# A change to a kernel

A Trainium2 kernel in raw Bass. Each change is traced through the code before it is run; then its result is given, and at the end why.

## The inputs

From the reference program:

~~~python
D_MODEL = 1024
BATCH = 1
SEQ = 256
DEPTH = 2
GRID_W = 64
CTX_LEN = 256
HEAD_DIM = 64
NORM_EPS = 1e-6
POOL_WIDTH = D_MODEL // 4
POOL_WINDOWS = (2, 4, 8, 16)
POOL_GROUP = POOL_WIDTH // 4
GLA_WIDTH = D_MODEL // 4
GLA_DK = 64
GLA_DV = 64
GLA_HEADS = GLA_WIDTH // GLA_DV
GLA_GATE_RANK = 16
GLA_GATE_NORM = 16.0
GLA_CHUNK = 64
ATTN_WIDTH = D_MODEL // 2
ATTN_Q_HEADS = ATTN_WIDTH // HEAD_DIM
ATTN_KV_HEADS = ATTN_Q_HEADS // 4
ATTN_KV_WIDTH = ATTN_KV_HEADS * HEAD_DIM
Q_BLOCK = 128
ROPE_THETA = 10000.0
MLP_HIDDEN = 4 * D_MODEL
IN_SIZES = (POOL_WIDTH,
            GLA_HEADS * GLA_DK, GLA_HEADS * GLA_DK,
            GLA_WIDTH, GLA_WIDTH,
            GLA_GATE_RANK, GLA_GATE_RANK,
            ATTN_WIDTH, ATTN_KV_WIDTH, ATTN_KV_WIDTH)
IN_WIDTH = sum(IN_SIZES)
MIX_WIDTH = POOL_WIDTH + GLA_WIDTH + ATTN_WIDTH
N_MIXERS = 2
RMS_EPS = 1e-6
L2_EPS = 1e-6
GDN_HEADS = 8
GDN_DK = 128
GDN_DV = 128
GDN_CONV = 4
GDN_CHUNK = 64
N_DIL_GROUPS = 3
def setup_inputs(seed=0):
    out = dict(first_inputs(seed))
    for name, value in second_inputs(seed + 1).items():
        if name != "x":
            out[name + "_2"] = value
    return out
def setup_inputs(seed=0):
    import zlib
    import numpy as np
    out = dict(_drawn_inputs(seed))
    spreads = {}
    factors = {'g_mix': 2.881,
     'b_gate': 7.24,
     'g_gla': 7.588,
     'g_q': 8.0,
     'g_k': 8.0,
     'norm_mix_2': 4.828,
     'norm_ffn_2': 5.134,
     'gdn_norm_w_2': 8.0,
     'dil_q_norm_2': 23.267,
     'dil_k_norm_2': 21.939}
    for name, (base, spread) in spreads.items():
        noise = np.random.default_rng([zlib.crc32(name.encode()), seed]).standard_normal(out[name].shape)
        drawn = base * np.exp(spread * noise) if base else spread * noise
        out[name] = __import__('jax').numpy.asarray(drawn.astype(out[name].dtype))
    for name, factor in factors.items():
        out[name] = (out[name] * factor).astype(out[name].dtype)
    return out
~~~

## The kernel

This version passes the check below. Parts that the changes do not touch are left out, as marked.

~~~python
from contextlib import ExitStack
import numpy as np
import concourse.bass as bass
from concourse import mybir
F32 = mybir.dt.float32
F32R = mybir.dt.float32r
U8 = mybir.dt.uint8
ALU = mybir.AluOpType
ACT = mybir.ActivationFunctionType
AX = mybir.AxisListType
D = 1024
UW = 2080
# ... lines 13 to 31 left out
    def then_inc(self, signal, *keys):
        by = signal.up(keys)
        if self.ins is not None:
            self.ins.then_inc(signal.sem, by)
class Engine:
    def __init__(self):
        self.eng, self.held, self.j, self.cap, self.squared = None, {}, 0, 10 ** 9, None
    def begin(self, eng):
        self.eng, self.held, self.j, self.cap, self.squared = eng, {}, 0, 10 ** 9, None
    def wait_ge(self, signal, key):
        if self.eng is None:
            return
        v = signal.at[key]
        if self.held.get(signal, 0) < v:
            self.held[signal] = v
            self.eng.wait_ge(signal.sem, v)
    def matmul(self, o, l, r, start, stop):
        return Made(None if self.eng is None else self.eng.matmul(o, l, r, start=start, stop=stop))
# ... lines 50 to 53 left out
    def transpose(self, o, i, idn):
        return Made(None if self.eng is None else self.eng.transpose(o, i, idn))
    def act(self, o, i, f, **k):
        return Made(None if self.eng is None else self.eng.activation(o, i, f, **k))
    def copy(self, o, i):
        return Made(None if self.eng is None else self.eng.tensor_copy(o, i))
    def tt(self, o, a, b, op):
        return Made(None if self.eng is None else self.eng.tensor_tensor(o, a, b, op))
    def ts(self, o, a, s1, s2, op0, op1=None):
        if self.eng is None:
            return Made(None)
        if s2 is None:
            return Made(self.eng.tensor_scalar(o, a, s1, None, op0))
        return Made(self.eng.tensor_scalar(o, a, s1, s2, op0, op1))
    def stt(self, o, a, s, b, op0, op1):
        return Made(None if self.eng is None else self.eng.scalar_tensor_tensor(o, a, s, b, op0, op1))
    def reduce(self, o, i, op, **k):
        return Made(None if self.eng is None else self.eng.tensor_reduce(o, i, AX.X, op, **k))
# ... lines 72 to 75 left out
    def memset(self, o, v):
        return Made(None if self.eng is None else self.eng.memset(o, v))
    def dma(self, o, i):
        return Made(None if self.eng is None else self.eng.dma_start(o, i))
# ... lines 80 to 83 left out
        self.banks, self.n = banks, 0
# ... lines 85 to 89 left out
        self.aps, self.bank, self.before, self.had = aps, {}, {}, {}
# ... lines 91 to 95 left out
    def of(self, key):
        return self.aps[self.bank[key]]
class Tile:
    def __init__(self, i, j, name, idx, k0, nk, c0, n):
        self.i, self.j, self.name, self.idx, self.k0, self.nk, self.c0, self.n = i, j, name, idx, k0, nk, c0, n
    def of(self, ap):
        return ap[:, 0:self.nk * self.n].rearrange("p (k n) -> p k n", k=self.nk)
def weave(*streams):
    live = [[0.0, 1.0 / n, g] for g, n in streams]
    while live:
        x = min(live, key=lambda y: y[0])
        x[0] += x[1]
        if next(x[2], live) is live:
            live = [y for y in live if y is not x]
# ... lines 110 to 119 left out
def program(nc, T, out):
    ctx = ExitStack()
    with ctx:
# ... lines 123 to 136 left out
        CF = sb("CF", 2304)
# ... lines 138 to 147 left out
        R8 = sb("R8", 1536)
        SM = sb("SM", 1744)
        KZ = sb("KZ", 1024)
        banks = Banks([ctx.enter_context(nc.psum_tensor(f"ps{i}", [128, 512], F32))[:, :] for i in range(8)])
# ... lines 152 to 154 left out
        def cf(i, n=128):
            return CF[:, 128 * i:128 * i + n]
        IDN, TRIF, TRIB, SSUF, SPRE, ONE16, MSKT, MSKN = [cf(i) for i in range(8)]
        LM = CF[:, 1024:1920].rearrange("p (l n) -> p l n", l=7)
        ROPE = CF[:, 1920:2048].rearrange("p (t c r i) -> p t c r i", t=2, c=2, r=2)
        at = [0]
        def small(n):
            a = at[0]
            at[0] += n
            assert at[0] <= 1744
            return SM[:, a:a + n]
        NH = small(32)
# ... lines 167 to 173 stand in the diff
        GGLA = small(128).rearrange("p (l d) -> p l d", l=2)
        GNW = small(128)
        DQK = small(128).rearrange("p (a d) -> p a d", a=2)
        ALD = small(16)
        WP = small(256).rearrange("p (l a d) -> p l a d", l=2, a=2)
        ecol = small(8)
        HM = small(2)
        s_pj = [small(8) for _ in range(4)]
        s_at = [small(24) for _ in range(2)]
        s_tn = [small(2) for _ in range(4)]
        s_gl = [small(4) for _ in range(4)]
        s_l2 = [small(16) for _ in range(2)]
        s_dg = small(16)
        s_go = [small(4) for _ in range(4)]
# ... lines 188 to 203 stand in the diff
        pe_gemm = signal("gemm")
        act_mod, pe_mod, dve_mod = signal("mod_row"), signal("mod_turn"), signal("mod_col")
        act_tn, pool_tn, dve_tn, pe_tn = [signal(n) for n in ("norm_act", "norm_rstd", "norm_dve", "norm_turn")]
        act_pj, pool_pj, dve_pj, pe_pj = [signal(n) for n in ("feat_act", "feat_pool", "feat_dve", "feat_turn")]
# ... lines 208 to 225 left out
        tiles, split_tiles, tile_of = [], [], {}
        def use(name, idx, k0, nk, c0, n, split=True):
            key = (name, idx, k0, c0)
            if key not in tile_of:
# ... lines 230 to 237 left out
                tile_of[key] = t
            return tile_of[key]
        def load_weights():
            for t in tiles:
# ... lines 242 to 248 left out
                sp.dma(t.of(t.raw), src).then_inc(w_land[t.i % NRAW], t.i)
# ... lines 250 to 252 left out
        def act_splits(upto):
            while act.j <= min(upto, act.cap, len(split_tiles) - 1):
                t = split_tiles[act.j]
                for h, a, b in halves_of(t):
# ... lines 257 to 259 left out
                    act.act(t.hi[:, a:b], t.raw[:, a:b], ACT.Copy).then_inc(act_w, ("hi", t.i, h))
# ... lines 261 to 292 left out
        def act_rows(key, ws, tls, evac=None):
            for c, w in enumerate(ws):
                for ti in tls:
                    if ti == tls[0]:
                        act_splits(tile_of[w[0], w[1], w[2], w[4]].j + 1)
# ... lines 298 to 300 left out
        def dve_rows(key, ws, tls, evac=None):
            for c, w in enumerate(ws):
                for ti in tls:
                    if ti == tls[0]:
                        dve_splits(tile_of[w[0], w[1], w[2], w[4]].j + 1)
# ... lines 306 to 319 left out
        def pe_modulate(m):
            l, ch = chunks[m]
            b = banks.take(("mod", m), ring)
            wait_free(("mod", m))
            for k0 in (0, 4):
                t = use("w_mod", l, k0, 4, 512 * ch, 512, False)
# ... lines 326 to 347 stand in the diff
            dve.wait_ge(pe_mod, ("turn", m))
            b = banks.of(("modt", m))
            dve.copy(MODC[:, l, :, ch // 2, 4 * (ch % 2):4 * (ch % 2) + 4], b[:, 0:8].rearrange("p (k s) -> p s k", s=2)).then_inc(
                dve_mod, ("free", ("modt", m)), ("col", m))
# ... lines 352 to 355 left out
        def dve_modend(l, c0, c1):
            js = slice(c0 // 2, c1 // 2)
            dve.wait_ge(dve_mod, ("col", 12 * l + c1 - 1))
            dve.wait_ge(dve_c, "cols")
            for sq in range(2):
                dve.tt(MODC[:, l, sq, js], MODC[:, l, sq, js], BMv[:, l, js], ALU.add).then_inc(dve_mod, ("bias", l, c1))
            dve.wait_ge(dve_mod, ("bias", l, c1))
            for j in range(2):
                if c0 <= 6 * j + 2 < c1:
                    for sq in range(2):
                        dve.stt(GS[:, l, sq, j, :], MODC[:, l, sq, 3 * j + 1, :], 1.0, VCv[:, j, l, :], ALU.add, ALU.mult).then_inc(
                            dve_mod, ("gain", l, j))
        def pe_mods(ms):
            for m in ms:
                pe_modulate(m)
                yield
                pe_modturn(m)
                yield
        def act_mods(ms):
            for m in ms:
                act_modulate(m)
                yield
                yield
        def dve_mods(ms):
            for m in ms:
# ... lines 381 to 388 stand in the diff
            return GS[:, l, ti // 2, j, :], MODC[:, l, ti // 2, 3 * j, :], ("gain", l, j)
        def block(t, ti):
            wide = t in ("in0", "mlp0", "in1", "mlp1")
# ... lines 392 to 400 left out
        def pool_rstd(t, ti):
            s = s_tn[ti]
            pool.wait_ge(act_tn, ("sq", t, ti, 1))
            pool.tt(s[:, 0:1], s[:, 0:1], s[:, 1:2], ALU.add).then_inc(pool_tn, ("sum", t, ti))
            pool.wait_ge(pool_tn, ("sum", t, ti))
            pool.ts(s[:, 0:1], s[:, 0:1], 1.0 / D, EPS, ALU.mult, ALU.add).then_inc(pool_tn, ("mean", t, ti))
            pool.wait_ge(pool_tn, ("mean", t, ti))
            pool.tt(s[:, 0:1], s[:, 0:1], NH[:, 0:1], ALU.pow).then_inc(pool_tn, ("rstd", t, ti))
        def dve_norm(t, ti, had=None, row=None):
            dve.wait_ge(pool_tn, ("rstd", t, ti))
            if had is not None:
                dve.wait_ge(pe_tn, ("turn", t, had, 1))
                if row is None:
                    dve.wait_ge(dve_tn, ("lo", t, had, 1))
            xb, s = XNb[ti % 2], s_tn[ti][:, 0:1]
            if row is None:
                dve.ts(xb, XRt[:, ti, :], s, None, ALU.mult).then_inc(dve_tn, ("xn", t, ti))
            else:
                dve.stt(xb, XRt[:, ti, :], s, row, ALU.mult, ALU.mult).then_inc(dve_tn, ("xn", t, ti))
        def pe_norm(t, ti):
            xb = XNb[ti % 2]
            for h in range(2):
# ... lines 423 to 426 left out
                for i in range(4):
                    k = 4 * h + i
                    m = pe.transpose(b[:, 128 * i:128 * i + 128], xb[:, 128 * k:128 * k + 128], IDN)
                m.then_inc(pe_tn, ("turn", t, ti, h))
        def act_turned(t, ti, modulated):
            hi, _, cs = block(t, ti)
            xb = XNb[ti % 2]
            for h in range(2):
                ks = slice(4 * h, 4 * h + 4)
                b = banks.of(("tn", t, ti, h))
                act.wait_ge(pe_tn, ("turn", t, ti, h))
                if not modulated:
                    act.act(hi[:, ks, cs], h4(b), ACT.Copy).then_inc(act_tn, ("hi", t, ti, h))
# ... lines 440 to 450 left out
                act.act(hi[:, ks, cs], h4(xb[:, 512 * h:512 * h + 512]), ACT.Copy).then_inc(act_tn, ("hi", t, ti, h))
        def dve_turned(t, ti, modulated):
            hi, lo, cs = block(t, ti)
            xb = XNb[ti % 2]
            if modulated:
                g, sh, done = gain_of(t, ti)
                b = banks.of(("tn", t, ti, 1))
                dve.wait_ge(pe_tn, ("turn", t, ti, 1))
# ... lines 459 to 481 left out
        def small_loads():
# ... lines 483 to 493 left out
            yield DQK[:, 0, :], T["dil_q_norm_2"][0, :].partition_broadcast(128)
            yield DQK[:, 1, :], T["dil_k_norm_2"][0, :].partition_broadcast(128)
            yield ALD[:, 0:8], T["gdn_a_log_2"][0, :].partition_broadcast(128)
            yield ALD[:, 8:16], T["gdn_dt_bias_2"][0, :].partition_broadcast(128)
        def sp_start():
            sp.dma(CROW[0:1, :], T["c_ctx"].rearrange("(a n) -> a n", a=1)).then_inc(ld_c, "c_ctx")
            sp.dma(CROW[1:2, :], T["c"]).then_inc(ld_c, "c")
            sp.dma(CF[:, 0:128], T["cf"][:, 0:128]).then_inc(ld_id, "idn")
        def pe_start():
            b = banks.take("crow", ring)
            pe.wait_ge(act_c, "silu")
            pe.wait_ge(ld_id, "idn")
            for k in range(8):
                m = pe.transpose(b[:, 2 * k:2 * k + 2], CROW[:, 128 * k:128 * k + 128], IDN[0:2, 0:2])
            m.then_inc(pe_c, "crow")
            pe.wait_ge(dve_c, "sc")
# ... lines 510 to 516 left out
            pe.wait_ge(ld_small, "all")
            pe.transpose(b[:, 0:68], vr[0:68, :], IDN[0:68, 0:68])
            pe.transpose(b[:, 128:224], v_ap[0:96, 1, :], IDN[0:96, 0:96])
            pe.transpose(b[:, 256:352], CWR, IDN[0:96, 0:96]).then_inc(pe_c, "cols")
            for ti in range(4):
                pe_norm("in0", ti)
        def act_start():
            act.dma(XRt[:, 2:4, :], T["x"][0].rearrange("(t p) d -> p t d", p=128)).then_inc(ld_x, "x")
            act.dma(XRt[:, 0:2, :], T["ctx"][0].rearrange("(t p) d -> p t d", p=128)).then_inc(ld_ctx, "ctx")
            act.wait_ge(ld_c, "c")
            act.act(CROW, CROW, ACT.Silu).then_inc(act_c, "silu")
            for o, i in small_loads():
                m = act.dma(o, i)
                m.then_inc(ld_small, "all")
            for ti in range(4):
                act.wait_ge(*((ld_ctx, "ctx") if ti < 2 else (ld_x, "x")))
                for c in range(2):
# ... lines 534 to 540 stand in the diff
            for ti in range(4):
                act_turned("in0", ti, True)
            act_splits(1)
# ... lines 544 to 551 stand in the diff
                dve_modturn(m)
            b = banks.of("cols")
            dve.wait_ge(pe_c, "cols")
            dve.copy(VC, b[:, 0:68])
            dve.copy(BMC, b[:, 128:224])
            dve.copy(CWC, b[:, 256:352]).then_inc(dve_c, ("free", "cols"), "cols")
            dve_modend(0, 0, 4)
            for ti in range(4):
                dve_turned("in0", ti, True)
                if ti < 2:
# ... lines 562 to 570 stand in the diff
            pool.memset(KZ[:, :], 0.0).then_inc(pool_c, "kz")
            pool.wait_ge(dve_c, "wz")
            for l in range(2):
                for d in range(2):
                    pool.dma(WG[16 * d:16 * d + 16, l, 256 * d:256 * d + 256], T["w_gate"][l, d]).then_inc(ld_wg, "all")
                    pool.dma(WG[32:33, l, 256 * d:256 * d + 256], T["b_gate"][l, d:d + 1, :]).then_inc(ld_wg, "all")
# ... lines 577 to 601 left out
        COLS = {"akv": (1824, 256), "aq": (1312, 512), "gr": (1024, 288), "pq": (0, 512), "kv": (512, 512)}
        NAMES = ("akv", "aq", "gr", "pq", "kv")
        def tls_of(name, l):
            return UPD[l] if name in ("aq", "pq") else ALLT
        def proj_spec(name, l):
            return spec("w_in", l, 0, 8, *COLS[name])
        PSTEPS = [[(n, c, ti) for n in NAMES for c in range(2) for ti in tls_of(n, l)] for l in range(2)]
        TURNED = [(l, n, ti) for l in range(2) for n in NAMES for ti in tls_of(n, l) if n != "kv" or ti in UPD[l]]
# ... lines 610 to 627 left out
        def pe_feature(l, n, ti):
# ... lines 629 to 632 left out
            if n in ("akv", "aq"):
                pe.wait_ge(dve_pj, ("row", l, n, ti))
                for a in range(1 if n == "akv" else 4):
                    m = pe.transpose(b[:, 128 * a:128 * a + 128], st[:, 128 * a:128 * a + 128], IDN)
            elif n == "gr":
                pe.wait_ge(act_pj, ("row", l, n, ti))
                m = pe.transpose(b[0:32, 0:128], st[:, 0:32], IDN)
            else:
                pe.wait_ge(act_pj if n == "pq" else dve_pj, ("row", l, n, ti))
                for a in range(2):
                    m = pe.transpose(b[:, 128 * a:128 * a + 128], st[:, 128 * a:128 * a + 128], IDN)
            m.then_inc(pe_pj, ("turn", l, n, ti))
# ... lines 645 to 650 left out
                        act_splits(tile_of["w_in", l, 4 * c, COLS[n][0]].j + 1)
# ... lines 652 to 656 left out
        def act_given(l, n, ti):
            ps = banks.of(((n, l), ti))
            act.wait_ge(pe_gemm, ("acc", (n, l), ti))
            if n in ("akv", "aq", "gr", "pq"):
                st, had, s = st_of(l, n, ti)
                if had:
                    act.wait_ge(pe_pj, ("turn", *had))
# ... lines 664 to 666 left out
            elif n == "gr":
                m = act.act(st[:, 0:32], ps[:, 256:288], ACT.Copy)
                if ti in UPD[l]:
                    m.then_inc(act_pj, ("row", l, n, ti))
                    act.act(UG[:, ti, :], ps[:, 0:256], ACT.Silu).then_inc(act_pj, ("free", ((n, l), ti)), ("silu", l, ti))
                else:
                    m.then_inc(act_pj, ("free", ((n, l), ti)), ("row", l, n, ti))
            elif n == "pq":
                act.act(PU[:, ti, :], ps[:, 0:256], ACT.Copy).then_inc(act_pj, ("p", l, ti))
                act.act(st[:, 0:256], ps[:, 256:512], ACT.Copy).then_inc(act_pj, ("free", ((n, l), ti)), ("row", l, n, ti))
        def act_feature(l, n, ti):
# ... lines 678 to 682 left out
            act.wait_ge(pe_pj, ("turn", l, n, ti))
# ... lines 684 to 688 left out
            elif n == "aq":
                act.act(QT[:, :, cs], h4(b), ACT.Copy, scale=0.125).then_inc(act_pj, free, ("qt", l, ti))
            else:
                to, scale, what = (GQT, 0.125, "gq") if n == "pq" else (GKT, 1.0, "gk")
                act.act(to[:, :, cs], b[:, 0:256].rearrange("p (a t) -> p a t", a=2), ACT.Copy, scale=scale).then_inc(
                    act_pj, free, (what, l, ti))
        def pool_project(l):
            steps = PSTEPS[l]
            for s in range(len(steps) + LAG):
                if s < len(steps) and steps[s][1] == 1:
                    n, c, ti = steps[s]
                    if n in ("akv", "aq"):
# ... lines 701 to 703 left out
                        pool.ts(sv, sv, 1.0 / 64, EPS, ALU.mult, ALU.add).then_inc(pool_pj, ("mean", l, n, ti))
                        pool.wait_ge(pool_pj, ("mean", l, n, ti))
                        pool.tt(sv, sv, NH[:, 0:nh], ALU.pow).then_inc(pool_pj, ("rstd", l, n, ti))
                    elif n == "gr" and ti in UPD[l]:
                        pool.wait_ge(act_pj, ("silu", l, ti))
                        pool.wait_ge(ld_small, "all")
# ... lines 710 to 712 left out
        def dve_project(l):
            steps = PSTEPS[l]
            for s in range(len(steps) + LAG):
# ... lines 716 to 718 left out
                        dve_splits(tile_of["w_in", l, 4 * c, COLS[n][0]].j + 1)
# ... lines 720 to 724 left out
                if r := given(steps, s - LAG):
                    if r[0] == "gr":
                        b = banks.of(("f", l, "gr", r[2]))
                        dve.wait_ge(pe_pj, ("turn", l, "gr", r[2]))
                        dve.copy(RT[0:32, 128 * r[2]:128 * r[2] + 128], b[0:32, 0:128]).then_inc(
                            dve_pj, ("free", ("f", l, "gr", r[2])), ("rt", l, r[2]))
                yield
        def dve_given(l, n, ti):
            ps = banks.of(((n, l), ti))
            if n in ("akv", "aq"):
# ... lines 735 to 737 left out
                if n == "akv":
                    dve.copy(UA[:, ti, :], ps[:, 128:256]).then_inc(dve_pj, ("av", l, ti))
                dve.reduce(s[:, 0:nh], st[:, 0:64 * nh].rearrange("p (h d) -> p h d", h=nh), ALU.add).then_inc(dve_pj, ("sum", l, n, ti))
            elif n == "kv":
# ... lines 742 to 744 left out
                if ti < 2:
                    if ti in UPD[l]:
                        dve.copy(UK[:, ti, :], ps[:, 0:256])
                    else:
                        dve.copy(UK[:, ti, :], ps[:, 0:256]).then_inc(dve_pj, free, ("gv", l, ti))
                if ti in UPD[l]:
                    st, had, _ = st_of(l, n, ti)
                    if had:
                        dve.wait_ge(pe_pj, ("turn", *had))
                    dve.copy(st[:, 0:256], ps[:, 0:256]).then_inc(dve_pj, free, ("gv", l, ti), ("row", l, n, ti))
        def dve_qk(l, n, ti):
# ... lines 756 to 772 left out
            dve.wait_ge(ld_small, "all")
            m = dve.tt(v, v, mid(GQK[:, l, 0 if n == "aq" else 1, :], nh), ALU.mult)
            if ti < 2:
                m.then_inc(dve_pj, ("row", *k))
# ... lines 777 to 781 left out
            dve.wait_ge(ld_cf, "cf")
# ... lines 783 to 791 left out
            dve.tt(x4[:, :, :, 1, :], x4[:, :, :, 1, :], s4[:, :, :, 1, :], ALU.add).then_inc(dve_pj, ("row", *k))
        UNITS = [[(sq, qt, h) for sq in SEQS[l] for qt in range(2) for h in range(8)] for l in range(2)]
        def pe_attention(l):
# ... lines 795 to 834 left out
        def act_attention(l):
            units = UNITS[l]
            for step in range(len(units) + 3):
                if step < len(units):
                    sq, qt, h = units[step]
                    nk, ti = 2 + 2 * sq, 2 * sq + qt
                    s = s_at[ti % 2]
                    act.wait_ge(dve_at, ("mx", l, step))
                    if step >= 4:
                        act.wait_ge(pe_at, ("pt", l, step - 4))
                    act.act(PBb[step % 4][:, 0:128 * nk], banks.of(("s", l, step))[:, 0:128 * nk], ACT.Exp, bias=s[:, h:h + 1],
                            accum_out=s[:, 8 + h:9 + h]).then_inc(act_at, ("free", ("s", l, step)), ("e", l, step))
                yield
                u = step - 2
                if 0 <= u < len(units) and u % 2 == 0:
                    n = 128 * (2 + 2 * units[u][0])
                    act.wait_ge(pe_at, ("pt", l, u))
                    if u >= 2:
                        act.wait_ge(pe_at, ("o", l, u - 2))
                    act.act(PTb[0][:, 0:n], banks.of(("pt", l, u))[:, 0:n], ACT.Copy).then_inc(act_at, ("free", ("pt", l, u)), ("p", l, u))
                yield
                yield
        def dve_attention(l):
            units = UNITS[l]
            for step in range(len(units) + 3):
                if step < len(units):
                    sq, qt, h = units[step]
                    nk, ti = 2 + 2 * sq, 2 * sq + qt
                    dve.wait_ge(pe_at, ("s", l, step))
                    dve.reduce(s_at[ti % 2][:, h:h + 1], banks.of(("s", l, step))[:, 0:128 * nk], ALU.max, negate=True).then_inc(
                        dve_at, ("mx", l, step))
                yield
                u = step - 2
                if 0 <= u < len(units) and u % 2:
                    n = 128 * (2 + 2 * units[u][0])
                    dve.wait_ge(pe_at, ("pt", l, u))
                    if u >= 2:
                        dve.wait_ge(pe_at, ("o", l, u - 2))
                    dve.copy(PTb[1][:, 0:n], banks.of(("pt", l, u))[:, 0:n]).then_inc(dve_at, ("free", ("pt", l, u)), ("p", l, u))
                yield
                u = step - 3
                if 0 <= u < len(units) and units[u][2] == 7:
                    sq, qt, h = units[u]
                    ti = 2 * sq + qt
                    s = s_at[ti % 2]
                    dve.wait_ge(act_at, ("e", l, u))
                    dve.reciprocal(s[:, 16:24], s[:, 8:16]).then_inc(dve_at, ("rc", l, ti))
                    dve.wait_ge(dve_at, ("rc", l, ti))
                    dve.wait_ge(pe_at, ("o", l, u))
                    ao = XN[:, 512 * ti:512 * ti + 512]
                    dve.tt(ao.rearrange("p (h d) -> p h d", h=8), banks.of(("o", l, ti)).rearrange("p (h d) -> p h d", h=8),
                           last(s[:, 16:24], 64), ALU.mult).then_inc(dve_at, ("free", ("o", l, ti)), ("ao", l, ti))
                yield
        def projected(l):
            return ("used", tile_of["w_in", l, 4, COLS["kv"][0]].i)
        def pe_attended(l):
            for ti in UPD[l]:
                b = banks.take(("at", l, ti), ring)
                wait_free(("at", l, ti))
                pe.wait_ge(dve_at, ("ao", l, ti))
                for i in range(4):
                    m = pe.transpose(b[:, 128 * i:128 * i + 128], XN[:, 512 * ti + 128 * i:512 * ti + 128 * i + 128], IDN)
                m.then_inc(pe_mx, ("at", l, ti))
                yield
        def act_attended(l):
            act.wait_ge(pe_gemm, projected(l))
            for ti in UPD[l]:
                act.wait_ge(pe_mx, ("at", l, ti))
                act.act(MH[:, 4:8, 128 * ti:128 * ti + 128], h4(banks.of(("at", l, ti))), ACT.Copy).then_inc(act_mx, ("at", l, ti))
                yield
        def dve_attended(l):
            for ti in UPD[l]:
                cs = slice(128 * ti, 128 * ti + 128)
                dve.wait_ge(act_mx, ("at", l, ti))
                dve.tt(ML[:, 4:8, cs], h4(banks.of(("at", l, ti))), MH[:, 4:8, cs].bitcast(F32), ALU.subtract).then_inc(
                    dve_mx, ("free", ("at", l, ti)), ("at", l, ti))
                yield
        def pe_pooling(l):
            for sq in SEQS[l]:
                mp = XNb[sq]
                b = banks.take(("pm", l, sq), ring)
                wait_free(("pm", l, sq))
                pe.wait_ge(ld_pm, "pm")
                pe.wait_ge(act_pj, ("p", l, 2 * sq + 1))
                for g in range(4):
                    o = b[64 * (g % 2):64 * (g % 2) + 64, 256 * (g // 2):256 * (g // 2) + 256]
                    for tin in range(2):
                        m = pe.matmul(o, PU[:, 2 * sq + tin, 64 * g:64 * g + 64], PMv[:, tin, g, :], tin == 0, tin == 1)
                m.then_inc(pe_mx, ("pm", l, sq))
                yield
                for hf in range(2):
                    p = slice(64 * hf, 64 * hf + 64)
                    b = banks.take(("pw", l, sq, hf), ring)
                    wait_free(("pw", l, sq, hf))
                    pe.wait_ge(act_mx, ("pm", l, sq))
                    pe.wait_ge(ld_small, "all")
                    for a in range(2):
                        m = pe.matmul(b[p, 256 * a:256 * a + 256], WP[p, l, a, :], mp[p, 256 * a:256 * a + 256], True, True)
                    m.then_inc(pe_mx, ("pw", l, sq, hf))
                yield
        def act_pooling(l):
            for sq in SEQS[l]:
                mp = XNb[sq]
                act.wait_ge(pe_mx, ("pm", l, sq))
                act.wait_ge(pe_mx, ("at", l, UPD[l][-1]))
                act.act(mp[:, 0:512], banks.of(("pm", l, sq)), ACT.Copy).then_inc(act_mx, ("free", ("pm", l, sq)), ("pm", l, sq))
                yield
                for hf in range(2):
                    p = slice(64 * hf, 64 * hf + 64)
                    act.wait_ge(dve_mx, ("ps", l, sq, hf))
                    act.act(MH[p, 0:2, 256 * sq:256 * sq + 256], mp[p, 512:1024].rearrange("p (a t) -> p a t", a=2), ACT.Copy).then_inc(
                        act_mx, ("ps", l, sq, hf))
                yield
        def dve_pooling(l):
            for sq in SEQS[l]:
                mp = XNb[sq]
                yield
                for hf in range(2):
                    p = slice(64 * hf, 64 * hf + 64)
                    b = banks.of(("pw", l, sq, hf))
                    dve.wait_ge(pe_mx, ("pw", l, sq, hf))
                    for a in range(2):
                        m = dve.ts(mp[p, 512 + 256 * a:768 + 256 * a], b[p, 256 * a:256 * a + 256], SPC[p, l, a:a + 1], None, ALU.mult)
                    m.then_inc(dve_mx, ("free", ("pw", l, sq, hf)), ("ps", l, sq, hf))
                for hf in range(2):
                    p = slice(64 * hf, 64 * hf + 64)
                    cs = slice(256 * sq, 256 * sq + 256)
                    dve.wait_ge(act_mx, ("ps", l, sq, hf))
                    dve.tt(ML[p, 0:2, cs], mp[p, 512:1024].rearrange("p (a t) -> p a t", a=2), MH[p, 0:2, cs].bitcast(F32),
                           ALU.subtract).then_inc(dve_mx, ("pool", l, sq))
                yield
# ... lines 966 to 1008 left out
        def pe_gla(l, sq):
# ... lines 1010 to 1120 left out
        def act_gla(l, sq):
            g = View(l, sq)
            M, did, V, G = pe_gl[sq], act_gl[sq], dve_gl[sq], pool_gl[sq]
            def of(*k):
                return banks.of(("gla", l, sq, *k)), ("free", ("gla", l, sq, *k))
# ... lines 1126 to 1208 left out
        def dve_gla(l, sq):
            g = View(l, sq)
            M, A, did, G = pe_gl[sq], act_gl[sq], dve_gl[sq], pool_gl[sq]
            def of(*k):
                return banks.of(("gla", l, sq, *k)), ("free", ("gla", l, sq, *k))
# ... lines 1214 to 1648 left out
        def dve_ab():
            for ti in TLS:
                dve.wait_ge(pe_gemm, ("ab", ti))
                dve.copy(AB[:, ti - 2, :], banks.of(("ab", ti))[:, 0:16]).then_inc(dve_gd, ("free", ("ab", ti)), ("ab", ti))
# ... lines 1653 to 1662 left out
        def act_conv(c):
# ... lines 1664 to 1666 left out
            for f in range(2):
# ... lines 1668 to 1674 left out
                act.act(raws_of(cc)[:, 3:259], b[:, 256 * f:256 * f + 256], ACT.Copy).then_inc(act_gd, ("raw", cc), *said)
# ... lines 1676 to 1679 left out
        def dve_conv(c):
            dve_splits(tile_of["gdn_w_in_2", 0, 0, 256 * c].j + 1)
            for f in range(2):
# ... lines 1683 to 1685 left out
                dve.ts(q, r[:, 0:256], CWv[:, 0, cc:cc + 1], None, ALU.mult).then_inc(dve_gd, ("conv", cc, 0))
                for w in range(1, 4):
                    dve.wait_ge(dve_gd, ("conv", cc, w - 1))
                    dve.stt(q, r[:, w:w + 256], CWv[:, w, cc:cc + 1], q, ALU.mult, ALU.add).then_inc(dve_gd, ("conv", cc, w))
# ... lines 1690 to 1722 left out
        def dve_l2(c0, scale):
# ... lines 1724 to 1727 left out
            dve.ts(r, banks.of(("l2s", c0))[:, 0:16], 16.0 * scale, EPS * scale, ALU.mult, ALU.add).then_inc(
# ... lines 1729 to 1755 left out
        def dve_gates_of_rule():
            sv = s_dg.rearrange("p (t h) -> p t h", t=2)
            dve.wait_ge(dve_gd, ("ab", 3))
            dve.tt(Av, Av, mid(ALD[:, 8:16], 2), ALU.add).then_inc(dve_gd, "dt")
            dve.wait_ge(act_gd, "be")
            dve.ts(BE, BE, 1.0, None, ALU.add).then_inc(dve_gd, "be1")
# ... lines 1762 to 1764 left out
            dve.stt(Av, Av, 0.0, sv, ALU.max, ALU.add).then_inc(dve_gd, "sp")
# ... lines 1766 to 1769 left out
            dve.ts(Av, Av, -16.0, None, ALU.mult).then_inc(dve_gd, "g")
# ... lines 1771 to 1804 left out
        def pe_inverses():
# ... lines 1806 to 1825 left out
            for li in range(1, 7):
# ... lines 1827 to 1846 left out
                for gi in range(4):
# ... lines 1848 to 1850 left out
                    for i in range(4):
                        m = pe.transpose(b[:, SL[i]], TTb[gi][:, SL[i]], IDN)
                    m.then_inc(pe_iv, ("t", li, gi))
                yield
        def act_inverses():
# ... lines 1856 to 1861 left out
            for li in range(1, 7):
                for gi in range(4):
# ... lines 1864 to 1866 left out
                    act.act(CP[gi], banks.of(("c", li, gi))[:, 0:256], ACT.Copy).then_inc(act_iv, ("free", ("c", li, gi)), ("c", li, gi))
# ... lines 1868 to 1870 left out
                    continue
                for gi in range(4):
                    act.wait_ge(pe_iv, ("t", li, gi))
                    act.act(half(TB[gi], 0, li), half(banks.of(("t", li, gi)), 0, li), ACT.Copy).then_inc(
# ... lines 1875 to 1880 stand in the diff
                engine.wait_ge(pe_iv, ("mt", gi))
            elif li:
                engine.wait_ge(pe_iv, ("c", li - 1, gi))
            engine.tt(h4(EXb[gi]), h4(NB[gi]), mid(LM[:, li, :], 4), ALU.mult).then_inc(did, ("mask", li, gi))
# ... lines 1885 to 1900 left out
        def dve_inverses():
# ... lines 1902 to 1915 left out
            for gi in range(4):
                dve.wait_ge(pool_iv if gi % 2 else dve_iv, ("mask", 0, gi))
                dve.tt(h4(TB[gi]), mid(IDN, 4), h4(EXb[gi]), ALU.subtract).then_inc(dve_iv, ("t", gi))
                dve.wait_ge(pe_iv, ("mt", gi))
                dve.tt(h4(TTb[gi]), mid(IDN, 4), h4(banks.of(("mt", gi))), ALU.subtract).then_inc(
# ... lines 1921 to 2377 left out
        def dve_dproject():
            dve.wait_ge(pe_gemm, ("acc", (("fd", 0), 1), 3))
            for s in range(len(DSTEPS)):
# ... lines 2381 to 2384 left out
                if c == 1 and kind == "qk":
                    n, _, sv = nrm_of(x, ti)
                    dve.wait_ge(act_pj, ("dsq", x, ti))
                    dve.reduce(sv, n.rearrange("p (h d) -> p h d", h=8), ALU.add).then_inc(dve_pj, ("dsum", x, ti))
                if c == 1 and kind == "v" and ti == 3:
                    dve.wait_ge(pe_gemm, ("acc", ("dv", x), ti))
                    dve.copy(VD[:, 1, 512 * x:512 * x + 512], banks.of((("dv", x), ti))).then_inc(dve_pj, ("free", (("dv", x), ti)), ("dv", x))
# ... lines 2392 to 2443 left out
        def act_dattention():
            for step in range(len(DUNITS) + 3):
# ... lines 2446 to 2454 left out
                if 0 <= u < len(DUNITS):
# ... lines 2456 to 2459 left out
                    act.act(PTd[u % 2][:, 0:n], banks.of(("dp", u, 0))[:, 0:n], ACT.Copy).then_inc(
                        act_at, ("free", ("dp", u, 0)), ("dp", u, 0))
                u = step - 3
                if 0 <= u < len(DUNITS) and u % 4 == 3:
# ... lines 2464 to 2466 left out
                    act.act(OH[:, c, :], banks.of(("do", c))[:, 0:256], ACT.Copy).then_inc(act_at, ("doh", c))
        def dve_dattention():
            dve.wait_ge(ld_di, "di")
            for step in range(len(DUNITS) + 3):
                if step < len(DUNITS):
# ... lines 2472 to 2477 left out
                    for g in range(3):
                        b = banks.of(("ds", g // 2, step))
                        o = b[:, 256 * g:256 * g + n] if g < 2 else b[:, 0:n]
                        dve.stt(lg[:, n * g:n * g + n], DI[:, qt, g, 0:n], -slope(g, h), o, ALU.mult, ALU.add).then_inc(
                            dve_at, ("dl", step), *([("free", ("ds", g // 2, step))] if g else []))
                    dve.wait_ge(dve_at, ("dl", step))
                    dve.reduce(s[:, 0:1], lg[:, 0:3 * n], ALU.max, negate=True).then_inc(dve_at, ("dm", step))
                u = step - 1
                if 0 <= u < len(DUNITS):
# ... lines 2487 to 2491 left out
                    dve.ts(p[:, 0:3 * n], p[:, 0:3 * n], s[:, 2:3], None, ALU.mult).then_inc(dve_at, ("dn", u))
                u = step - 2
                if 0 <= u < len(DUNITS) and DUNITS[u][1]:
# ... lines 2495 to 2497 left out
                    dve.copy(PTd[u % 2][:, 512:768], banks.of(("dp", u, 4))[:, 0:256]).then_inc(
# ... lines 2499 to 2629 left out
        def left(l):
            return len(PSTEPS[l]) + LAG - solo(l)
        def souls(l):
            return 3 * (len(UNITS[l]) + 3)
# ... lines 2634 to 2640 stand in the diff
            gring.set(0, 1, 2, 3)
            ring.set(4, 5, 6)
            pe_start()
            for l in range(2):
                gring.set(0, 1, 2, 3)
                ring.set(4, 5, 6)
                p = pe_project(l)
# ... lines 2648 to 2661 stand in the diff
                pe_mlp(l)
            pe_final()
            ring.set(5, 6, 7)
            oring.set(4)
# ... lines 2666 to 2671 left out
            pe_dattention()
            ring.set(4, 5, 6)
            pe_out("do", DIL_OUT, rows_of("dil"), dil_need, "ffn1")
            pe_ffn(1, None)
        def act_program():
            act_start()
            for l in range(2):
                if l == 0:
# ... lines 2680 to 2692 stand in the diff
            act_gdn()
            act_ffn(0, "dil")
            act_dproject()
            act_dattention()
            act_out("do", DIL_OUT, "ffn1")
            act_ffn(1, None)
        def dve_program():
            dve_start()
            for l in range(2):
                if l == 0:
# ... lines 2703 to 2714 stand in the diff
            dve_gdn()
            dve_ffn(0, "dil")
            dve_dproject()
            dve_dattention()
            dve_out("do", DIL_OUT, "ffn1")
            dve_ffn(1, None)
        def pool_program():
            pool_start()
            for l in range(2):
                run(pool_project(l))
                if l == 0:
                    weave((pool_gla(l, 0), 28), (pool_gla(l, 1), 26))
                else:
# ... lines 2728 to 2733 stand in the diff
            pool_gdn()
            pool.wait_ge(dve_tn, ("xn", "ffn0", 3))
            pool_row("dil")
            pool_out("dil")
# ... lines 2738 to 2741 left out
        def sp_program():
            sp_start()
            load_weights()
            for ti in TLS:
                for c in range(2):
                    sp.wait_ge(dve_rs, ("x", "end", c, ti))
                sp.dma(out[0, 128 * ti - 256:128 * ti - 128, :], XRt[:, ti, :]).then_inc(st_out, "end")
            sp.wait_ge(st_out, "end")
# ... lines 2750 to 2756 left out
        banks.had = {}
# ... lines 2758 to 2778 left out
def constants():
# ... lines 2780 to 2796 left out
    cf = np.concatenate(cols, axis=1).astype(f)
# ... lines 2798 to 2835 left out
~~~

## The check

Each version is built for the chip and then run in the instruction-level simulator with its race detector on. The run must end, and the outputs must be finite and agree with the reference within bounds. A version can fail by a data race, a semaphore race, a deadlock, NaN or inf, wrong values, a read of memory that it has not written, or a refusal by the build. The simulator fills memory that was never written with NaN and refuses most reads of bytes that still belong to an earlier tile.

## Change 1, to the kernel above

~~~diff
--- before.py
+++ after.py
@@ -167,7 +167,6 @@
         VC = small(68)
         BMC = small(96)
         CWC = small(96)
-        SC2 = small(16).rearrange("p (k s) -> p k s", k=8)
         MODC = small(192).rearrange("p (l s j k) -> p l s j k", l=2, s=2, j=6)
         GS = small(64).rearrange("p (l s j k) -> p l s j k", l=2, s=2, j=2)
         GQK = small(256).rearrange("p (l a d) -> p l a d", l=2, a=2)
@@ -188,16 +187,18 @@
         s_da = [small(3) for _ in range(8)]
         RT = R8[:, 0:512]
         WG = R8[:, 512:1536].rearrange("p (l n) -> p l n", l=2)
-        ROWS = R8[64:66, 0:1024]
+        ROWS = CF[:, 1024:1536]
+        SC2 = CF[:, 1536:1792].rearrange("p (k s) -> p k s", k=8)
+        SEL = CF[:, 1792:1794]
         CROW = AR[0:2, 0:1024]
         signals = []
         def signal(name, by=1):
             s = Signal(ctx.enter_context(nc.semaphore(name)), by)
             signals.append(s)
             return s
-        ld_c, ld_id, ld_x, ld_ctx, ld_small, ld_wg, ld_cf, ld_mu, ld_pm, ld_gf, ld_row, ld_di, st_out = [
+        ld_c, ld_id, ld_x, ld_ctx, ld_small, ld_wg, ld_cf, ld_mu, ld_pm, ld_gf, ld_row, ld_di, ld_lm, st_out = [
             signal(n, 16) for n in ("ld_c", "ld_id", "ld_x", "ld_ctx", "ld_small", "ld_wg", "ld_cf", "ld_mu", "ld_pm",
-                                    "ld_gf", "ld_row", "ld_di", "st_out")]
+                                    "ld_gf", "ld_row", "ld_di", "ld_lm", "st_out")]
         w_land = [signal(f"w_land{i}", 16) for i in range(NRAW)]
         act_c, dve_c, pe_c, pool_c = [signal(n) for n in ("act_const", "dve_const", "pe_const", "pool_const")]
         act_w, dve_w = signal("w_hi"), signal("w_lo")
@@ -326,22 +327,19 @@
                 v = t.of(t.raw)
                 pe.wait_ge(w_land[t.i % NRAW], t.i)
                 for k in range(4):
-                    i = pe.matmul(b[64:66, :], SC2[:, k0 + k, :], v[:, k, :], k0 + k == 0, k0 + k == 7)
+                    i = pe.matmul(b[32 * k:32 * k + 32, :], SC2[:, k0 + k, :], v[:, k, :], k0 == 0, k0 == 4)
                 i.then_inc(pe_gemm, ("used", t.i), ("mod", m))
         def act_modulate(m):
             act.wait_ge(pe_gemm, ("mod", m))
-            if m >= 2:
-                act.wait_ge(pe_mod, ("turn", m - 2))
-            h = m % 2
-            act.act(ROWS[:, 512 * h:512 * h + 512], banks.of(("mod", m))[64:66, :], ACT.Copy).then_inc(
-                act_mod, ("free", ("mod", m)), ("row", m))
+            if m >= 1:
+                act.wait_ge(pe_mod, ("turn", m - 1))
+            act.act(ROWS, banks.of(("mod", m)), ACT.Copy).then_inc(act_mod, ("free", ("mod", m)), ("row", m))
         def pe_modturn(m):
-            h = m % 2
             b = banks.take(("modt", m), ring)
             wait_free(("modt", m))
             pe.wait_ge(act_mod, ("row", m))
             for i in range(4):
-                o = pe.transpose(b[:, 2 * i:2 * i + 2], ROWS[:, 512 * h + 128 * i:512 * h + 128 * i + 128], IDN[64:66, 64:66])
+                o = pe.matmul(b[:, 2 * i:2 * i + 2], ROWS[:, 128 * i:128 * i + 128], SEL, True, True)
             o.then_inc(pe_mod, ("turn", m))
         def dve_modturn(m):
             l, ch = chunks[m]
@@ -381,8 +379,8 @@
                 yield
                 dve_modturn(m)
                 l, ch = chunks[m]
-                if ch == 11:
-                    dve_modend(l, 4 if l == 0 else 0, 12)
+                if ch in (3, 11):
+                    dve_modend(l, 0 if ch == 3 else 4, ch + 1)
                 yield
         def gain_of(t, ti):
             l, j = {"in0": (0, 0), "mlp0": (0, 1), "in1": (1, 0), "mlp1": (1, 1)}[t]
@@ -534,7 +532,8 @@
                     act_square("in0", ti, c, 7)
             for m in range(4):
                 act_modulate(m)
-            act.dma(CF[:, 128:2048], T["cf"][:, 128:2048]).then_inc(ld_cf, "cf")
+            act.dma(CF[:, 128:1024], T["cf"][:, 128:1024]).then_inc(ld_cf, "cf")
+            act.dma(CF[:, 1920:2048], T["cf"][:, 1920:2048]).then_inc(ld_cf, "cf")
             act.wait_ge(pe_c, "crow")
             act.dma(AR[:, 2048:3072], T["mu"]).then_inc(ld_mu, "mu")
             act.dma(PMD[:, :], T["pm"]).then_inc(ld_pm, "pm")
@@ -544,8 +543,12 @@
         def dve_start():
             dve.memset(R8[0:33, 512:1536], 0.0).then_inc(dve_c, "wz")
             dve.memset(RT[32:33, :], 1.0).then_inc(dve_c, "ones")
+            dve.memset(SC2, 0.0).then_inc(dve_c, "sc0")
+            dve.wait_ge(ld_id, "idn")
+            dve.reduce(SEL, IDN.rearrange("p (g c) -> p c g", g=4)[:, 0:2, :], ALU.add).then_inc(dve_c, "sel")
             dve.wait_ge(pe_c, "crow")
-            dve.copy(SC2, banks.of("crow")[:, 0:16].rearrange("p (k s) -> p k s", k=8)).then_inc(dve_c, ("free", "crow"), "sc")
+            dve.wait_ge(dve_c, "sc0")
+            dve.copy(SC2[:, :, 0:2], banks.of("crow")[:, 0:16].rearrange("p (k s) -> p k s", k=8)).then_inc(dve_c, ("free", "crow"), "sc")
             dve_norm("in0", 0)
             dve_norm("in0", 1)
             for m in range(4):
@@ -562,9 +565,10 @@
                     dve_norm("in0", ti + 2, ti)
             dve.wait_ge(ld_mu, "mu")
             dve.copy(MU[:, :], AR[:, 2048:3072]).then_inc(dve_c, "mu")
-            dve.wait_ge(ld_cf, "cf")
-            dve.ts(HM[:, 0:1], LM[:, 6, 0:1], -1.0, 1.0, ALU.mult, ALU.add)
-            dve.copy(HM[:, 1:2], LM[:, 6, 0:1]).then_inc(dve_c, "hm")
+            for x in range(2):
+                dve.memset(HM[0:64, x:x + 1], 1.0 - x)
+                m = dve.memset(HM[64:128, x:x + 1], 1.0 * x)
+            m.then_inc(dve_c, "hm")
             dve_splits(1)
         def pool_start():
             pool.memset(NH, -0.5).then_inc(pool_c, "nh")
@@ -1875,6 +1879,7 @@
                         act_iv, ("free", ("t", li, gi)), ("t", li, gi))
                 yield
         def mask(engine, did, li, gi):
+            engine.wait_ge(ld_lm, "lm")
             engine.wait_ge(dve_iv, ("n", gi))
             if li == 1:
                 engine.wait_ge(dve_iv, ("t", gi))
@@ -2634,7 +2639,7 @@
         def chain(*gs):
             for g in gs:
                 yield from g
-        M1, M2 = range(4, 12), range(12, 24)
+        MODS = [(range(4, 12), range(12, 16)), (range(16, 20), range(20, 24))]
         def projections_cap(engine):
             engine.cap = tile_of["w_in", 0, 4, COLS["kv"][0]].j
         def pe_program():
@@ -2648,14 +2653,14 @@
                 advance(p, solo(l))
                 ring.set(5, 6, 7)
                 oring.set(4)
-                weave((p, left(l)), (pe_attention(l), souls(l)), *([(pe_mods(M1), 16)] if l == 0 else []))
+                weave((p, left(l)), (pe_attention(l), souls(l)), (pe_mods(MODS[l][0]), 2 * len(MODS[l][0])))
                 grings[0].set(0, 1, 5)
                 grings[1].set(2, 3, 6)
                 ring.set(4, 7)
                 if l == 0:
-                    weave((chain(pe_attended(l), pe_pooling(l)), 8), (pe_gla(l, 0), 28), (pe_gla(l, 1), 26), (pe_mods(M2), 24))
+                    weave((chain(pe_attended(l), pe_pooling(l)), 8), (pe_gla(l, 0), 28), (pe_gla(l, 1), 26), (pe_mods(MODS[0][1]), 8))
                 else:
-                    weave((chain(pe_attended(l), pe_gla(l, 0), pe_pooling(l)), 7), (pe_gla(l, 1), 26))
+                    weave((chain(pe_attended(l), pe_gla(l, 0), pe_pooling(l)), 7), (pe_gla(l, 1), 26), (pe_mods(MODS[1][1]), 8))
                 gring.set(0, 1, 2, 3)
                 ring.set(4, 5, 6)
                 pe_wout(l)
@@ -2680,13 +2685,13 @@
                     projections_cap(act)
                 p = act_project(l)
                 advance(p, solo(l))
-                weave((p, left(l)), (act_attention(l), souls(l)), *([(act_mods(M1), 16)] if l == 0 else []))
+                weave((p, left(l)), (act_attention(l), souls(l)), (act_mods(MODS[l][0]), 2 * len(MODS[l][0])))
                 if l == 0:
-                    weave((chain(act_attended(l), act_pooling(l)), 8), (act_gla(l, 0), 28), (act_gla(l, 1), 26), (act_mods(M2), 24))
+                    weave((chain(act_attended(l), act_pooling(l)), 8), (act_gla(l, 0), 28), (act_gla(l, 1), 26), (act_mods(MODS[0][1]), 8))
                     act.wait_ge(dve_gl[1], ("lo", 0, 1))
                     act.cap = 10 ** 9
                 else:
-                    weave((chain(act_attended(l), act_gla(l, 0), act_pooling(l)), 7), (act_gla(l, 1), 26))
+                    weave((chain(act_attended(l), act_gla(l, 0), act_pooling(l)), 7), (act_gla(l, 1), 26), (act_mods(MODS[1][1]), 8))
                 act_wout(l)
                 act_mlp(l)
             act_final()
@@ -2703,12 +2708,12 @@
                     projections_cap(dve)
                 p = dve_project(l)
                 advance(p, solo(l))
-                weave((p, left(l)), (dve_attention(l), souls(l)), *([(dve_mods(M1), 16)] if l == 0 else []))
+                weave((p, left(l)), (dve_attention(l), souls(l)), (dve_mods(MODS[l][0]), 2 * len(MODS[l][0])))
                 if l == 0:
-                    weave((chain(dve_attended(l), dve_pooling(l)), 8), (dve_gla(l, 0), 28), (dve_gla(l, 1), 26), (dve_mods(M2), 24))
+                    weave((chain(dve_attended(l), dve_pooling(l)), 8), (dve_gla(l, 0), 28), (dve_gla(l, 1), 26), (dve_mods(MODS[0][1]), 8))
                     dve.cap = 10 ** 9
                 else:
-                    weave((chain(dve_attended(l), dve_gla(l, 0), dve_pooling(l)), 7), (dve_gla(l, 1), 26))
+                    weave((chain(dve_attended(l), dve_gla(l, 0), dve_pooling(l)), 7), (dve_gla(l, 1), 26), (dve_mods(MODS[1][1]), 8))
                 dve_wout(l)
                 dve_mlp(l)
             dve_final()
@@ -2728,6 +2733,8 @@
                     pool.wait_ge(pe_at, ("s", 1, len(UNITS[1]) - 1))
                     pool_row("gdn")
                     run(pool_gla(l, 0), pool_gla(l, 1))
+                    pool.wait_ge(pe_mod, ("turn", 23))
+                    pool.dma(CF[:, 1024:1920], T["cf"][:, 1024:1920]).then_inc(ld_lm, "lm")
                 pool_wout(l)
                 pool_mlp(l)
             pool_final()
~~~

### Trace

1. The diff, hunk by hunk.
   - `SC2` leaves SM. `ROWS` becomes `CF[:, 1024:1536]`, `SC2` becomes `CF[:, 1536:1792]` as 8 by 32, and `SEL` is `CF[:, 1792:1794]`. All three lie inside `LM`. There is a new semaphore `ld_lm`.
   - `pe_modulate` writes four 32-partition strips of one bank. `act_modulate` copies the full bank to a single `ROWS` and waits for turn m-1. `pe_modturn` becomes a matmul with `SEL`.
   - `dve_mods` calls `dve_modend` at ch 3 and ch 11.
   - The `cf` load is split to skip columns 1024:1920.
   - `dve_start` clears `SC2`, builds `SEL` and fills `HM` by memset.
   - `mask` waits for `ld_lm`.
   - `M1, M2` become `MODS`: modulation chunks 16..23 move into layer 1's two weaves on PE, ACT and DVE.
   - Pool loads `LM` after `("turn", 23)`.

2. Is the strip matmul legal and correct? The lhsT `SC2[:, k0 + k, :]` is 128 by 32, and the output is `b[32*k:32*k+32, :]`, 512 fp32, which is one bank. With k0=0 all four k have start true; with k0=4 all four have stop true. The Trainium skill's PSUM page says `first_mm` clears bits per bank and written quadrant, so the start for k=1 (partitions 32..63) leaves the k=0 strip alone. Strip k holds chunks k and k+4. Start partitions 0/32/64/96 are the column tile positions. This is sound.

3. Does `SEL` recombine the strips? `IDN.rearrange("p (g c) -> p c g", g=4)[:, 0:2, :]` is [128, 2, 4]; summed over g it gives 1 where p % 32 == c. The matmul with `ROWS[:, 128*i:128*i+128]` gives out[j, c] = the sum over g of ROWS[32g+c, 128i+j], the full sum, in the same 2-column layout as before. Rows 2..31 of each strip are zero because SC2's other columns are cleared, so no NaN enters.

4. Ordering of the constants: DVE clears `SC2` ("sc0"), waits `ld_id`, reduces `SEL` ("sel"), waits "sc0", and copies into columns 0:2 ("sc"). PE waits for "sc", which has a higher count on `dve_c` than "sel", so both operands are ready for PE.

5. Single `ROWS`: ACT overwrites for m after `("turn", m-1)`, and PE reads after `("row", m)`. With modulate and turn issued per m, as in `pe_mods`, turn m-1 precedes row m and needs nothing from it. The issue lines inside `pe_start` are left out.

6. `HM`: the old code set it from `LM[:, 6, 0:1]`. The memsets give column 0 = 1 on partitions 0..63 and column 1 = 1 on 64..127, which is what a lower 64-block mask yields; the table itself is left out. The removed `ld_cf` wait on DVE recurs in `dve_qk` for ti >= 2. Both halves of the split load count toward "cf", as many loads do under "all".

7. `dve_modend`: m=11 gives (0, 4, 12), m=15 gives (1, 0, 4) with gain (1, 0), and m=23 gives (1, 4, 12) with gain (1, 1). The "in1" gain is made in layer 0's second weave, before "in1" needs it. The final bias key ("bias", 1, 12) survives.

8. The `LM` load: Pool waits for `("turn", 23)`, the last PE read of `ROWS` and `SEL`, with SC2's last read earlier on PE. Turn 23 follows row 23, ACT's last write. `mask` waits for "lm". The printed `LM` reader is covered.

9. Next question: what do the moved chunks do to the weight stream? `load_weights` walks `tiles` in the order of `use`, into raw slot `t.i % NRAW`. Each chunk uses two tiles (k0 = 0, 4). In layer 1 the PE order is now: w_in tiles mixed with 8 tiles of chunks 16..19, then 8 tiles of chunks 20..23 in the gla weave, then `pe_wout(1)`. The modulation tiles are not split (`False`), so in `split_tiles` the one after layer 1's last w_in tile is the first w_out tile, while in `tiles` at least 8 modulation tiles stand between.

10. Who asks for that w_out tile early? `act_project` calls `act_splits(tile_of["w_in", l, 4 * c, COLS[n][0]].j + 1)`, and `dve_project` does likewise. At n="kv", c=1 the argument is one past the last w_in tile: the w_out tile. The loop runs while `act.j <= min(upto, act.cap, ...)`. In layer 0 `projections_cap` sets cap to `tile_of["w_in", 0, 4, COLS["kv"][0]].j`, which stops exactly there. That call stands under `if l == 0:`, and `act.cap = 10 ** 9` follows layer 0's gla. The diff does not extend it, so nothing holds layer 1 back.

11. Running it: in layer 1's attention weave, ACT at kv c=1 reads `t.raw` of the w_out tile, which needs its DMA landed. SP fills that slot only after tile i - NRAW is released. Tiles i-8..i-1 belong to chunks 20..23. For NRAW of 8 or less, a chunk 20..23 tile must first be consumed by PE. PE reaches `pe_mods(range(20, 24))` only after finishing the attention weave, which needs ACT's `Exp` results for the remaining units. ACT is parked in front of those. DVE parks similarly. So ACT waits on SP, SP on PE, PE on ACT.

12. Could the ring be deep enough? A raw tile is 4*512 fp32 = 8 KiB per partition. NRAW is left out. Clearing the block needs at least 9 slots, 72 KiB of raw staging, and more if some of chunks 16..19 are still unissued then. The cap kept for layer 0, where the same interleave has more modulation tiles, suggests that the ring is short. In the old version layer 1 had no modulation tiles, so the look-ahead was harmless.

13. Remaining places: weave counts match two yields per chunk (8, 8, 8, 8 after the first 16). The Pool wait on turn 23 sits after `pool_gla`, so it adds no cycle of its own.

14. Weighing: the arithmetic, `SEL` and `LM` reuse hold. The uncapped split look-ahead across the modulation tiles in layer 1 closes a wait cycle on every schedule unless the raw ring is unusually deep. The forecast is a hang.

Verdict before the run: it deadlocks (chance of passing: 15 in 100).

### Result

The version deadlocked.

~~~text
DeadlockException: Deadlock detected!
simulate(): machine quiescent with 17 timeline(s) still parked — deadlock:
  core 0 I-12464: parked on SemWait { wait: SyncWait { sync_type: semaphore, id: 116, ant_name: Some("w_land2"), wait_mode: sem_ge_imm, wait_value: Some(560), wait_reg: None }, receive_overhead_ns: 4 }
  core 0 I-15116: parked on SemWait { wait: SyncWait { sync_type: semaphore, id: 121, ant_name: Some("w_hi"), wait_mode: sem_ge_imm, wait_value: Some(113), wait_reg: None }, receive_overhead_ns: 7 }
  core 0 I-17336: parked on SemWait { wait: SyncWait { sync_type: semaphore, id: 135, ant_name: Some("att_pe"), wait_mode: sem_ge_imm, wait_value: Some(137), wait_reg: None }, receive_overhead_ns: 8 }
[cut]
~~~

## Trying a fix

Steps 10 and 11 found it. The message parks one timeline on `w_land2` at 560, likely ACT waiting for layer 1's first w_out tile, and another on `w_hi` at 113, likely DVE behind it; the wait on `att_pe` at 137 is likely Pool's. The repair caps the look-ahead in layer 1 too and lifts the cap after its second weave.

~~~diff
--- before.py
+++ after.py
@@ -2641,6 +2641,6 @@
                 yield from g
         MODS = [(range(4, 12), range(12, 16)), (range(16, 20), range(20, 24))]
-        def projections_cap(engine):
-            engine.cap = tile_of["w_in", 0, 4, COLS["kv"][0]].j
+        def projections_cap(engine, l):
+            engine.cap = tile_of["w_in", l, 4, COLS["kv"][0]].j
         def pe_program():
             gring.set(0, 1, 2, 3)
@@ -2682,6 +2682,5 @@
             act_start()
             for l in range(2):
-                if l == 0:
-                    projections_cap(act)
+                projections_cap(act, l)
                 p = act_project(l)
                 advance(p, solo(l))
@@ -2693,4 +2692,5 @@
                 else:
                     weave((chain(act_attended(l), act_gla(l, 0), act_pooling(l)), 7), (act_gla(l, 1), 26), (act_mods(MODS[1][1]), 8))
+                    act.cap = 10 ** 9
                 act_wout(l)
                 act_mlp(l)
@@ -2705,6 +2705,5 @@
             dve_start()
             for l in range(2):
-                if l == 0:
-                    projections_cap(dve)
+                projections_cap(dve, l)
                 p = dve_project(l)
                 advance(p, solo(l))
@@ -2715,4 +2714,5 @@
                 else:
                     weave((chain(dve_attended(l), dve_gla(l, 0), dve_pooling(l)), 7), (dve_gla(l, 1), 26), (dve_mods(MODS[1][1]), 8))
+                    dve.cap = 10 ** 9
                 dve_wout(l)
                 dve_mlp(l)
~~~

ACT and DVE now stop splitting at layer 1's last w_in tile until chunks 20..23 have been issued, so PE can free the raw slots ahead of w_out. The splits keep their order and counts, and only their place moves. The risk is a fault hidden so far: a left-out reader of the `LM` columns, a bank order in layer 1's second weave, or a left-out wait that the early split supplied. Layer 0 already runs in this form, which favours a pass. Chance of passing: 75 in 100.

The patched version passed the check.

The run confirms the cap: the cycle is gone and the check finds no second fault. The patched version was not run on a chip. The patch cures the fault and gives up layer 1's early split of its first `w_out` tile. "Layer 0 already runs in this form" holds for DVE only: ACT in layer 0 also has `act.wait_ge(dve_gl[1], ("lo", 0, 1))` before the cap is lifted. The engines named for the parked waits are inferred: the message names none, and the lines that wait on `w_land` and `w_hi` in ACT's and DVE's splits are left out.

## Why change 1 failed

The deciding rule is in the code: `load_weights` follows `tiles`, the splits follow `split_tiles`, and a look-ahead must not cross as many unsplit tiles as the raw ring has slots, or more, where PE consumes those tiles only after work that waits on the engine that looks ahead. Before the change layer 1 had no modulation tiles there, so it needed no cap. A chip would hang as well: the waits are the program's own, and the Trainium skill's hang page lists unsatisfiable semaphore waits as a cause.

The trace in hindsight. The forecast was right. Steps 9 to 11 decided it.

Step 13 is false in "(8, 8, 8, 8 after the first 16)". `MODS` gives 16 once and then 8 three times, for chunks 12..15, 16..19 and 20..23. The conclusion is unaffected.

Step 12 rested on a guess, since `NRAW` is left out; the deadlock bears out that the ring is too short. Steps 5 and 6 leaned on left-out lines in `pe_start` and the mask table. The patched version keeps the code those steps cleared, and it passes.

To carry over. When unsplit loads are moved between two weight groups on a shared ring, compare the load order with the split order, and check that any look-ahead cap covers the layer that received them.
